# A change to a kernel

A Trainium2 kernel in raw Bass. Each change is traced through the code before it is run; then its result is given, and at the end why.

## The inputs

From the reference program:

~~~python
D_MODEL = 1024
BATCH = 1
SEQ = 256
DEPTH = 2
CHUNK = 64
D_PLE = 256
N_EVEN = (DEPTH + 1) // 2
N_ODD = DEPTH // 2
D_FF = 2816
A_HEADS = 8
A_KV_HEADS = 2
A_GROUP = A_HEADS // A_KV_HEADS
A_HEAD_DIM = 64
A_WIDTH = A_HEADS * A_HEAD_DIM
A_KV_WIDTH = A_KV_HEADS * A_HEAD_DIM
A_WINDOW = 128
A_PREV_CHUNKS = A_WINDOW // CHUNK
B_WIDTH = 512
B_BLOCKS = 8
B_BLOCK = B_WIDTH // B_BLOCKS
B_CONV = 4
RG_C = 8.0
AB_PROJ = A_WIDTH + 2 * A_KV_WIDTH + 2 * B_WIDTH
C_HEADS = 8
C_HEAD_DIM = 128
C_WIDTH = C_HEADS * C_HEAD_DIM
C_CONV = 4
C_PROJ = 4 * C_WIDTH + 2 * C_HEADS
DN_ALPHA = (2.0 * DEPTH) ** 0.25
DN_BETA = (8.0 * DEPTH) ** -0.25
LN_EPS = 1e-5
NORM_EPS = 1e-6
NEG = -1e30
GRID_W = 64
CTX_LEN = 256
HEAD_DIM = 64
A_GROUP_2 = A_HEADS // A_KV_HEADS
B_HEADS = 8
NA_ROWS = 8
NA_COLS = 16
Q_BLOCK = 128
ROPE_THETA = 10000.0
MLA_HEADS = 16
MLA_Q_LORA = 768
MLA_KV_LORA = 256
MLA_NOPE_DIM = 64
MLA_ROPE_DIM = 32
MLA_V_DIM = 64
CONV_WIDTH = 3
N_MOD = 6
EPS = 1e-6
def setup_inputs(seed=0):
    out = dict(first_inputs(seed))
    for name, value in second_inputs(seed + 1).items():
        if name != "x":
            out[name + "_2"] = value
    return out
def setup_inputs(seed=0):
    import zlib
    import numpy as np
    out = dict(_drawn_inputs(seed))
    spreads = {}
    factors = {'ple_bg': 8.0,
     'a_sinks': 8.0,
     'b_conv_b': 5.25,
     'b_ba': 8.0,
     'b_bx': 8.0,
     'c_norm_g': 8.0,
     'ctx_2': 5.83,
     'l0_q_gain_2': 8.0,
     'l0_k_gain_2': 8.0,
     'l0_rpb_2': 27.446,
     'l0_ln1_b_2': 2.795,
     'l0_conv_b_2': 8.0,
     'l0_ln2_b_2': 2.795,
     'l1_cq_gain_2': 8.0,
     'l1_ckv_gain_2': 8.0,
     'l1_w_uq_2': 5.629,
     'l1_ln1_b_2': 2.929,
     'l1_conv_b_2': 36.611,
     'l1_ln2_b_2': 2.867}
    for name, (base, spread) in spreads.items():
        noise = np.random.default_rng([zlib.crc32(name.encode()), seed]).standard_normal(out[name].shape)
        drawn = base * np.exp(spread * noise) if base else spread * noise
        out[name] = jnp.asarray(drawn.astype(out[name].dtype))
    for name, factor in factors.items():
        out[name] = (out[name] * factor).astype(out[name].dtype)
    return out
~~~

## The kernel

This version passes the check below. Parts that the changes do not touch are left out, as marked.

~~~python
from contextlib import ExitStack
import numpy as np
import concourse.bass as bass
from concourse import mybir
F32 = mybir.dt.float32
F32R = mybir.dt.float32r
ACT = mybir.ActivationFunctionType
ALU = mybir.AluOpType
AX = mybir.AxisListType
P = 128
D = 1024
KC = D // P
# ... lines 13 to 53 left out
CONSTS = [("ident", 128), ("mean", 128), ("ones", 128), ("mean64", 128), ("rot", 128),
# ... lines 55 to 86 left out
def _plan():
    raw = ffn = proj = 0
    for name, count in SECTIONS:
# ... lines 90 to 139 left out
        j0 = sum(1 for section, _ in AT if section == name)
# ... lines 141 to 153 left out
                FREED.append(("scored", 2 * (j + 1) if name == "alibi" else 12 + 4 * (j + 1)))
            else:
                raw += RAW[name][j]
                FREED.append(("raw", raw))
    first, last, both = TILE0["c_k"], TILE0["c_out"] + 8, TILE0["l0"]
    turn = {"ffn1_1": 0, "ffn2_1": 4, "l1": 0}
    gate = TILE0["ple_g_1"]
    for i in range(len(TILES)):
        name = max((k for k in reversed(TILE0) if TILE0[k] <= i), key=TILE0.get)
        if name == "ple_g_1":
            BUF.append((4, 5, 2, 3, 4, 5, 0, 1)[i - gate])
        elif first <= i < last:
            BUF.append((i - first) % 4)
        elif both <= i < both + 7 * NPAIR:
            BUF.append((i - both) % 4)
        else:
            BUF.append((i - TILE0[name] + turn[name]) % NB if name in turn else i % NB)
        PREV.append(max((j for j in range(i) if BUF[j] == BUF[i]), default=None))
NB = 6
_plan()
LNS = ["ffn1_0", "ab", "ffn2_0", "ffn1_1", "c", "ffn2_1", "l0_1x", "l0_1c", "l0_2x", "l0_2c", "l1_1", "l1_2"]
Z0 = {"ffn1_0": 0, "ab": 8, "ffn2_0": 16, "ffn1_1": 24, "c": 32, "ffn2_1": 40, "l0_1x": 48, "l0_1c": 56, "l0_2": 64,
      "l1_1": 80, "l1_2": 88}
LN_HALF = {"l0_1c": 1, "l0_2c": 1}
LN_BANKS = {"l0_1c": (0, 1), "l0_2x": (0, 1)}
# ... lines 179 to 186 stand in the diff
X_MADE = ["ffn1_0", "ffn1_1"]
LN_AB = {"ffn2_0": ("ab", 2), "ffn2_1": ("c", 10)}
X_AFTER = {"ffn1_0": "ab", "ab": "ffn2_0", "ffn2_0": "ple0", "ffn1_1": "c", "c": "ffn2_1", "ffn2_1": "ple1",
           "l0_1x": "l0_x", "l0_1c": "l0_c", "l1_1": "l1"}
FFN_LN = {"ffn1_0": "ffn1_0", "ffn2_0": "ffn2_0", "ffn1_1": "ffn1_1", "ffn2_1": "ffn2_1", "l1": "l1_2"}
ZIN = {k: i + 1 for i, k in enumerate(["ffn1_0", "ab", "ffn2_0", "ffn1_1", "c", "ffn2_1", "even", "l0_x", "l0_c",
                                       "odd", "l1"])}
XSPLITS = ["ffn1_0", "ab", "ab2", "ffn2_0", "ple0", "ffn1_1", "c", "c2", "ffn2_1", "ple1", "l0_x", "l0_c", "l1"]
ATT = [("ab", 8), ("e", 32), ("f", 16), ("m", 32)]
ATT0 = {"ab": 0, "e": 4, "f": 20, "m": 28}
class Steps:
    def __init__(self, sem, names):
        self.sem, self.names, self.done = sem, list(names), 0
    def __call__(self, name):
        assert self.names[self.done] == name, (self.names[self.done], name)
        self.done += 1
        return self.sem, 1
    def at(self, name):
        return self.sem, self.names.index(name) + 1
    def end(self):
        return self.sem, len(self.names)
def build_program(nc, wstream, params, consts, xin, cin, pin, wab, crow, out):
    with ExitStack() as top:
        pe, act, dve, pool, sp = nc.tensor, nc.scalar, nc.vector, nc.gpsimd, nc.sync
        sem = lambda name: top.enter_context(nc.semaphore(name))
# ... lines 212 to 231 left out
        Z = put("Z", [2, KC, T])
# ... lines 233 to 247 left out
        hT, sg, cg = (put(n, [4, T], over=("hsc", 4096 * i)) for i, n in enumerate(("hT", "sg", "cg")))
# ... lines 249 to 257 left out
        ps = top.enter_context(nc.psum_tensor("ps", [P, 8, 512], F32))
        def const(name):
            return CN[:, CCOL[name]:CCOL[name] + dict(CONSTS)[name]]
        def pcol(name, i=0, n=1):
            return PV[:, PCOL[name] + i:PCOL[name] + i + n]
        ident, mean, ones = const("ident"), const("mean"), const("ones")
        xs2, xo = (put(n, [KC, 2, T], F32R, ("XH", at)) for n, at in (("xs2", 16384), ("xo", 0)))
        flat = lambda buf, k: buf[:, 2 * k:2 * k + 2, :].rearrange("p a n -> p (a n)")
        row = lambda b: ps[:, b, 0:T]
        four = lambda b: ps[:, b, :].rearrange("p (u n) -> p u n", u=4)
        in_params, in_x0, in_consts, in_p, in_ctx, in_wab, out_done = (
            sem(n) for n in ("in_params", "in_x_first", "in_consts", "in_p", "in_ctx", "in_wab", "out_done"))
        in_x = [in_x0] + [sem(f"in_x_pair{q}") for q in (1, 2, 3)]
        slot_loaded = [sem(f"slot_loaded{i}") for i in range(RING)]
        high_part, low_part = sem("high_part_done"), sem("low_part_done")
        proj_done, raw_done = sem("proj_tile_done"), sem("raw_tile_done")
        gate_up_done, down_done = sem("gate_up_done"), sem("down_done")
        ada_done, in_cond = sem("ada_slot_done"), [sem("in_cond_x"), sem("in_cond_ctx")]
        x_high, x_low = sem("x_high_done"), sem("x_low_done")
        in_slot0, first_high, first_low = sem("in_slot0_first_half"), sem("first_half_high"), sem("first_half_low")
        silu_done, hidden_done = sem("silu_done"), sem("hidden_done")
        hidden_high, hidden_low = sem("hidden_high_done"), sem("hidden_low_done")
        conv_mid, conv_side = sem("conv_mid_done"), sem("conv_side_done")
        z_scaled, z_done, x_done = sem("z_scaled"), sem("z_done"), sem("x_done")
        mean_done, centred, squared, var_done = (sem(n) for n in ("mean_done", "centred", "squared", "var_done"))
        ln_done, rstd_done, z_normed, eps_set = (sem(n) for n in ("ln_done", "rstd_done", "z_normed", "eps_set"))
        z_paired_pool = sem("z_paired_by_pool")
# ... lines 285 to 290 stand in the diff
        mod_ready = sem("mod_ready")
        cond_ready = [sem("cond_x_ready"), sem("cond_ctx_ready")]
        scored, maxed, exped, normed = (sem("att_" + n) for n in ("scored", "maxed", "exped", "normed"))
        transposed, p_copied, valued, o_copied = (sem("att_" + n) for n in ("transposed", "p_copied", "valued", "o_copied"))
        sp_v, sp_a = sem("softplus_vector"), sem("softplus_scalar")
        in_order_v, in_order_a = sem("vector_in_order"), sem("scalar_in_order")
        out_even, out_odd = sem("out_even_blocks"), sem("out_odd_blocks")
        count_v, count_a = [0], [0]
        signal = {"wl": low_part, "pj": proj_done, "gu": gate_up_done, "dn": down_done, "ada": ada_done,
                  "raw": raw_done, "scored": scored}
        def vdone(ins):
            count_v[0] += 1
            ins.then_inc(in_order_v, 1)
            dve.wait_ge(in_order_v, count_v[0])
        def adone(ins):
            count_a[0] += 1
            ins.then_inc(in_order_a, 1)
            act.wait_ge(in_order_a, count_a[0])
        def slot(n):
            return ring[:, n % RING, :]
        def loaded(n):
            return slot_loaded[n % RING], 16 * (n // RING + 1)
        def tile_of(i):
            n, down, half = TILES[i]
            if down:
                return slot(n).rearrange("p (j c m) -> p j c m", j=2, m=P)[:, half, :, :]
# ... lines 317 to 346 left out
        def dve_xlow(name, src):
            k = 4 * XSPLITS.index(name)
# ... lines 349 to 353 left out
        def x_split(name):
            return x_low, 4 * (XSPLITS.index(name) + 1)
        def pe_tile(i, b, parts=None, x=xs):
            w = BUF[i]
            pe.wait_ge(low_part, i + 1)
            for c in range(KC):
                if parts is not None and c % 2 == 0:
                    pe.wait_ge(x_low, parts + c // 2 + 1)
                pe.matmul(row(b), wh[:, w, c, :], x[:, c, 0, :], start=(c == 0), stop=False)
                pe.matmul(row(b), wl[:, w, c, :], x[:, c, 0, :], start=False, stop=False)
                mm = pe.matmul(row(b), wh[:, w, c, :], x[:, c, 1, :], start=False, stop=(c == KC - 1))
            mm.then_inc(proj_done, 1)
        def pe_two_tiles(i, b, b2, parts, x=xs):
            pe.wait_ge(low_part, i + 2)
            for c in range(KC):
                if c % 2 == 0:
                    pe.wait_ge(x_low, parts + c // 2 + 1)
                for k, bank in enumerate((b, b2)):
                    w = BUF[i + k]
                    pe.matmul(row(bank), wh[:, w, c, :], x[:, c, 0, :], start=(c == 0), stop=False)
                    pe.matmul(row(bank), wl[:, w, c, :], x[:, c, 0, :], start=False, stop=False)
                    mm = pe.matmul(row(bank), wh[:, w, c, :], x[:, c, 1, :], start=False, stop=(c == KC - 1))
                    if c == KC - 1:
                        mm.then_inc(proj_done, 1)
        def x_parts(name):
            return 4 * XSPLITS.index(name)
# ... lines 380 to 418 left out
            vdone(dve.tensor_tensor(m, m, bias, ALU.add))
            for part in ones_at:
                m = MOD[:, layer, 8 * part:8 * part + 8, conds]
                dve.tensor_scalar(m, m, 1.0, None, ALU.add).then_inc(mod_ready, 1)
        def dve_adaln():
            dve_plus_bias(0, slice(0, 48), slice(0, 2), (1, 4))
            dve_plus_bias(1, slice(0, 16), slice(0, 2), (1,))
        def ln_half(name):
            return LN_HALF.get(name, 0)
        def ln_banks(name):
            return LN_BANKS.get(name, (4, 5))
        def ln_scratch(name):
            if LNS.index(name) < 6:
                return H[:, 1, 0:4, :], H[:, 0, :, :]
            return ln_sum[:, :, :], ln_sq[:, :, :]
        def ln_cols(name, c):
            n, j = LN_COLS.index(name[0:4]), ln_half(name)
            return (ln_col[:, n, k, c, j:j + 1] for k in range(2))
        def x_target(name, part, c):
            if name in ("l0_1x", "l0_1c"):
                return xc[:, ln_half(name), c, part, :]
            return xs[:, c, part, :]
        def x_whole(name, c):
            if name in ("l0_1x", "l0_1c"):
                return xc_whole[:, ln_half(name), c, 1, :]
# ... lines 444 to 451 stand in the diff
                mm = pe.matmul(row(ln_banks(name)[0]), mean, ln_scratch(name)[0][:, q, :], start=(q == 0), stop=(q == 3))
            mm.then_inc(mean_done, 1)
        def pe_variance(name):
            for q in range(4):
                pe.wait_ge(squares_paired, 4 * CENTRED.index(name) + q + 1)
                mm = pe.matmul(row(ln_banks(name)[1]), mean, ln_scratch(name)[1][:, 2 * q, :], start=(q == 0),
# ... lines 458 to 476 stand in the diff
        def pe_layer_norm(name, fill=(None, None)):
            pe_moments(name)
            for work in fill:
# ... lines 480 to 492 stand in the diff
                              ALU.add).then_inc(z_paired, 1)
        def z_pair(name, q):
            return Z[:, ln_half(name), 2 * q:2 * q + 2, :]
        def spread(a):
            return a.unsqueeze(1).broadcast_to([P, 2, T])
        def dve_centre(name, q):
            if q == 0:
                dve.wait_ge(mean_done, LNS.index(name) + 1)
            z = z_pair(name, q)
            dve.tensor_tensor(z, z, spread(row(ln_banks(name)[0])), ALU.subtract).then_inc(centred, 1)
        def dve_square_pair(name, q):
            sq = ln_scratch(name)[1]
            dve.wait_ge(squared, 4 * LNS.index(name) + q + 1)
            dve.tensor_tensor(sq[:, 2 * q, :], sq[:, 2 * q, :], sq[:, 2 * q + 1, :], ALU.add
                              ).then_inc(squares_paired if name in CENTRED else two_squares, 1)
        def dve_scaled(name, q):
            if q == 0:
                dve.wait_ge(rstd_done, LNS.index(name) + 1)
            if name in MOMENTS:
                dve.wait_ge(less_mean, 4 * MOMENTS.index(name) + q + 1)
# ... lines 513 to 518 stand in the diff
        def dve_gained(name, q):
            if q == 0:
                dve.wait_ge(rstd_done, LNS.index(name) + 1)
            dve.wait_ge(less_mean, 4 * MOMENTS.index(name) + q + 1)
            for c in (2 * q, 2 * q + 1):
                z = Z[:, 0, c, :]
                dve.scalar_tensor_tensor(z, z, pcol(LN_GB[name][0], c), rstd[:, 0:T], ALU.mult,
                                         ALU.mult).then_inc(z_gained, 1)
        def dve_low_of_gained(name, q):
            dve.wait_ge(x_high, x_parts(X_AFTER[name]) + q + 1)
            dve.wait_ge(z_gained, 8 * LNS.index(name) + 2 * q + 2)
            for c in (2 * q, 2 * q + 1):
                low = dve.scalar_tensor_tensor(xs[:, c, 1, :], Z[:, 0, c, :], pcol(LN_GB[name][1], c),
                                               xs[:, c, 0, :].bitcast(F32), ALU.add, ALU.subtract)
            low.then_inc(x_low, 1)
        def dve_x(name):
            dve.wait_ge(z_gained, 8 * LNS.index(name) + 8)
            for c in range(KC):
                dve.tensor_scalar(X[:, 0, c, :], Z[:, 0, c, :], pcol(LN_GB[name][1], c), None, ALU.add).then_inc(x_done, 1)
        def dve_modulated_low(name, q):
            k = x_parts(X_AFTER[name]) // 4 - XSPLITS.index("l0_x")
            for c in (2 * q, 2 * q + 1):
                g, b = ln_cols(name, c)
                dve.wait_ge(z_normed, 4 * LN_LATE.index(name) + q + 1)
                dve.tensor_scalar(x_whole(name, c), Z[:, ln_half(name), c, :], g, b, ALU.mult,
                                  ALU.add).then_inc(low_whole, 1)
            dve.wait_ge(x_high, x_parts(X_AFTER[name]) + q + 1)
            dve.wait_ge(low_whole, 8 * k + 2 * q + 2)
            c = slice(2 * q, 2 * q + 2)
            dve.tensor_tensor(x_target(name, 1, c), x_whole(name, c), x_target(name, 0, c).bitcast(F32),
                              ALU.subtract).then_inc(x_low, 1)
        def dve_layer_norm(name, ahead=()):
            for t in ahead[0:1]:
                dve_low(t)
            for q in range(4):
                dve_centre(name, q)
            for q in range(4):
                dve_square_pair(name, q)
            for t in ahead[1:2]:
                dve_low(t)
            dve_scaled(name, 0)
            dve_scaled(name, 1)
            if name in X_AFTER:
                dve_modulated_low(name, 0)
            dve_scaled(name, 2)
            if name in X_AFTER:
                dve_modulated_low(name, 1)
            dve_scaled(name, 3)
            if name in X_AFTER:
# ... lines 568 to 586 stand in the diff
            dve_low_of_gained(name, 1)
            dve_gained(name, 3)
            dve_low_of_gained(name, 2)
            dve_low_of_gained(name, 3)
# ... lines 591 to 597 stand in the diff
            dve_modulated_low(name, 1)
            dve_scaled(name, 3)
            dve_modulated_low(name, 2)
            dve_modulated_low(name, 3)
        def act_square(name, q):
            if name in CENTRED:
                act.wait_ge(centred, 4 * CENTRED.index(name) + q + 1)
            else:
                act.wait_ge(z_done, Z0[name] + 2 * q + 2)
            act.activation(ln_scratch(name)[1][:, 2 * q:2 * q + 2, :], z_pair(name, q), ACT.Square).then_inc(squared, 1)
        def act_factor(name):
            i, eps = LNS.index(name), int(LNS.index(name) >= 6)
            if name in CENTRED:
                act.wait_ge(var_done, i + 1)
                act.activation(lnv[:, 0:T], row(ln_banks(name)[1]), ACT.Ln, bias=ln_eps[:, eps:eps + 1]).then_inc(ln_done, 1)
            else:
                act.wait_ge(var_ready, MOMENTS.index(name) + 1)
                act.activation(lnv[:, 0:T], lnv[:, 0:T], ACT.Ln, bias=ln_eps[:, eps:eps + 1]).then_inc(ln_done, 1)
            act.wait_ge(ln_done, i + 1)
            act.activation(rstd[:, 0:T], lnv[:, 0:T], ACT.Exp, scale=-0.5).then_inc(rstd_done, 1)
        def act_x_high(name, c):
            if name in LN_GB:
                act.wait_ge(z_gained, 8 * LNS.index(name) + c + 1)
                h = act.activation(xs[:, c, 0, :], Z[:, 0, c, :], ACT.Identity, bias=pcol(LN_GB[name][1], c))
            else:
                g, b = ln_cols(name, c)
                act.wait_ge(z_normed, 4 * LN_LATE.index(name) + c // 2 + 1)
                h = act.activation(x_target(name, 0, c), Z[:, ln_half(name), c, :], ACT.Identity, scale=g, bias=b)
# ... lines 626 to 633 left out
        def act_moments(name):
            for q in range(4):
                act_square(name, q)
            act.wait_ge(mean_done, LNS.index(name) + 1)
            act.activation(rstd[:, 0:T], row(4), ACT.Square).then_inc(square_of_mean, 1)
        def x_normed(name):
            return x_done, 8 * (X_MADE.index(name) + 1)
        def act_scale(name, halves=slice(0, 1)):
            if name in X_AFTER.values():
                act.wait_ge(x_high, x_parts(name) + 4)
            act.activation(Z[:, halves, :, :], X[:, halves, :, :], ACT.Copy, scale=ALPHA).then_inc(z_scaled, 1)
        def act_residual_of_gained(name, c0, c1):
# ... lines 646 to 648 left out
            for c in range(c0, c1):
                z = act.activation(Z[:, 0, c, :], Z[:, 0, c, :], ACT.Identity, scale=ALPHA, bias=ln_eps[:, at + c:at + c + 1])
            if c1 == KC:
                z.then_inc(z_scaled, 1)
        def act_residual(name, c0=0, c1=KC):
            n, j = LN_COLS.index(name[0:4]), ln_half(name)
# ... lines 655 to 659 left out
            for c in range(c0, c1):
                z = act.activation(Z[:, j, c, :], Z[:, j, c, :], ACT.Identity, scale=ln_res[:, n, 0, c:c + 1],
# ... lines 662 to 778 left out
        def dve_ffn(f, name, src, coef, conv=None, ahead=0, after=(), beside=None):
# ... lines 780 to 800 left out
                dve.tensor_tensor(hT[:, k, :], sg[:, k, :], up, ALU.mult).then_inc(hidden_done, 1)
                dve.wait_ge(hidden_high, n + 1)
                dve.tensor_tensor(hl[:, t % 2, :], hT[:, k, :], hh[:, t % 2, :].bitcast(F32),
                                  ALU.subtract).then_inc(hidden_low, 1)
            for i in range(ahead if f else 2, 5):
                dve_low(i0 + i)
            hidden(0)
            dve_low(i0 + 5)
            for t in range(1, NT):
                if t + 1 < NT:
                    dve_low(i0 + 3 * t + 3)
                    dve_low(i0 + 3 * t + 4)
                else:
                    for i in after:
                        dve_low(i)
                hidden(t)
                if t + 1 < NT:
                    dve_low(i0 + 3 * t + 5)
                if f < 4 and (t + 1) // 2 in ADA_PAIRS:
                    dve_ada_both(f, t + 1 - 2 * ADA_PAIRS.start)
                if beside and t == 1:
                    beside()
            dve.wait_ge(z_scaled, ZIN[name])
            for c in range(KC):
                if c % 2 == 0:
                    dve.wait_ge(*((down_bank, 3 * min(f, 4) + c // 2 + 1) if c < 6 else
# ... lines 827 to 834 stand in the diff
                if t % per_slot == 0:
                    pe.wait_ge(*loaded(n))
                w = slot(n)[:, 0:kc * per_slot * M].rearrange("p (c m) -> p c m", c=kc)
                at, b = (t % per_slot) * M, bank(t)
                for c in range(kc):
                    mm = pe.matmul(ps[0:M, b, 0:N], w[:, c, at:at + M], rhs(c), start=(c == 0), stop=(c == kc - 1))
                mm.then_inc(raw_done, 1)
        def pe_tokens(w, kc, lhs, n_tt, cols, bank):
            for tt in range(n_tt):
                b = bank(tt)
                for c in range(kc):
                    mm = pe.matmul(ps[:, b, 0:cols], lhs(c, tt), w[:, c, :], start=(c == 0), stop=(c == kc - 1))
                mm.then_inc(raw_done, 1)
        def raw_tile(section, t):
            return raw_done, RAW0[section] + t + 1
        def dve_softplus(use, src, sign, dst, tmp, tmp2):
            vdone(dve.tensor_scalar(dst, src, sign, None, ALU.mult))
            vdone(dve.tensor_scalar(tmp, dst, -1.0, None, ALU.mult))
            dve.tensor_tensor(tmp, tmp, dst, ALU.min).then_inc(sp_v, 1)
            dve.wait_ge(sp_a, 2 * use + 1)
            dve.tensor_scalar(tmp2, tmp2, 1.0, None, ALU.add).then_inc(sp_v, 1)
            dve.wait_ge(sp_a, 2 * use + 2)
            vdone(dve.tensor_scalar(dst, dst, 0.0, None, ALU.max))
            vdone(dve.tensor_tensor(dst, dst, tmp, ALU.add))
        def act_softplus(use, tmp, tmp2):
# ... lines 860 to 976 left out
        ab_xb, ab_bg = put("ab_xb", [4, T], over=("Z", 8192)), put("ab_bg", [4, T], over=("Z", 12288))
        ab_tr, ab_ti = put("ab_tr", [4, T], over=("H", 8192)), put("ab_ti", [4, T], over=("H", 12288))
        ab_bx = put("ab_bx", [4, T + 3], over=("H", 0))
        ab_la, ab_a, ab_m1 = (put(n, [4, T], over=("hsc", 4096 * i)) for i, n in enumerate(("ab_la", "ab_a", "ab_m1")))
        ab_nsink = ab_cols[:, 0:8]
        ab_hba, ab_hbx, ab_sp, ab_e1, ab_c4, ab_e2 = (ab_cols[:, 8 + 4 * j:12 + 4 * j] for j in range(6))
        ab_pb = [put(f"ab_pb{j}", [1024], over=(b, at)) for j, (b, at) in enumerate((("xs", 0), ("xs", 4096), ("H", 0)))]
# ... lines 984 to 1006 left out
        att_ab = dict(name="ab", n=4, G=4, scores=ab_scores, pb=ab_pb, pt=ab_pt,
# ... lines 1008 to 1010 left out
        def pe_mixer_ab():
# ... lines 1012 to 1018 left out
            pe_two_tiles(t0, 0, 1, x_parts("ab"))
# ... lines 1020 to 1036 left out
            for n in range(KC):
                i, c = TILE0["ab_out"] + n, (n + 4) % KC
                pe.wait_ge(x_low, 4 * XSPLITS.index("ab2") + n // 2 + 1)
# ... lines 1040 to 1050 left out
        def act_mixer_ab():
# ... lines 1052 to 1056 left out
            act_scale("ab")
            for t in range(12):
# ... lines 1059 to 1065 left out
                if t >= 8:
                    act.wait_ge(*tile_done(t0 + t))
                    act.activation(ab_q[:, t - 8, :], row(t % 4), ACT.Copy, scale=0.125).then_inc(ab_out_a, 1)
# ... lines 1069 to 1083 left out
            act.activation(ab_k[:, :], row(0), ACT.Copy).then_inc(ab_out_a, 1)
# ... lines 1085 to 1109 left out
        def dve_mixer_ab():
# ... lines 1111 to 1131 left out
            for t in range(12):
# ... lines 1133 to 1138 left out
                if t < 8:
                    dve.wait_ge(*tile_done(t0 + t))
                    dst = ab_bx[:, t, 3:T + 3] if t < 4 else ab_bg[:, t - 4, :]
                    dve.tensor_copy(dst, row(t % 4)).then_inc(ab_out_v, 1)
# ... lines 1143 to 1162 left out
            t1, k = TILE0["ab_out"], 4 * XSPLITS.index("ab2")
# ... lines 1164 to 1169 left out
            for t in range(4):
                s = dve.tensor_tensor_scan(ab_tr[:, t, :], ab_a[:, t, :], ab_m1[:, t, :], 0.0, ALU.mult, ALU.add)
            vdone(s)
            def recurrence_out():
                dve.scalar_tensor_tensor(z, bg, 0.5, tr, ALU.mult, ALU.mult).then_inc(*lru_v("y"))
            def y_low(n, q):
                c = slice(2 * q, 2 * q + 2)
                dve.wait_ge(x_high, k + n + 1)
                dve.tensor_tensor(xs[:, c, 1, :], ab_y[:, c, :], xs[:, c, 0, :].bitcast(F32),
                                  ALU.subtract).then_inc(x_low, 1)
            def recurrence_low():
                y_low(0, 2)
                y_low(1, 3)
            idle = lambda: None
            dve_attention(att_ab, beside=[recurrence_out, idle, recurrence_low, idle, lambda: dve_low(t1 + 2),
                                   lambda: dve_low(t1 + 3)])
            for q in range(2):
                y_low(2 + q, q)
                dve_low(t1 + 4 + 2 * q)
                dve_low(t1 + 5 + 2 * q)
            for i in tiles("ffn2_0"):
                dve_low(i)
            dve.wait_ge(z_scaled, ZIN["ab"])
            for c in range(KC):
                if c % 2 == 0:
# ... lines 1195 to 1202 stand in the diff
            if section in SPLIT:
                dve.wait_ge(*tile_done(TILE0[section] + t))
            else:
                dve.wait_ge(*raw_tile(section, 8 * half + t))
            z = Z[:, half, t, :]
            dve.scalar_tensor_tensor(z, row(t % 4), coef, z, ALU.mult, ALU.add).then_inc(z_done, 1)
        ple_th = put("ple_th", [8, T], over=("Z", 8192))
        ple_pp = put("ple_pp", [8, T], over=("free", 512))
        ple_hb = put("ple_hb", [2, 8], over=("free", 0))
        ple_sum = sem("ple_summed")
        PLE_BANK = (2, 3, 0, 1)
        def pe_ple_proj(i, part):
            n = AT[f"ple_p_{i}", 0]
            if part == 0:
                pe.wait_ge(*loaded(n))
            w = slot(n).rearrange("p (c m) -> p c m", c=2)
            for t in range(4 * part, 4 * part + 4):
                for c in range(2):
                    mm = pe.matmul(ps[:, (6, 7, 0, 1)[t // 2], (t % 2) * T:(t % 2 + 1) * T], w[:, c, t * P:(t + 1) * P],
                                   PT_[:, i, c, :], start=(c == 0), stop=(c == 1), skip_group_check=True)
                mm.then_inc(raw_done, 1)
        def act_ple_proj(i, part):
            for k in (2 * part, 2 * part + 1):
                act.wait_ge(*raw_tile(f"ple_p_{i}", 2 * k + 1))
                act.activation(flat(ple_pp, k), ps[:, (6, 7, 0, 1)[k], :], ACT.Copy, scale=0.5).then_inc(ple_proj, 1)
# ... lines 1228 to 1234 left out
        def act_ple(i):
# ... lines 1236 to 1245 left out
            for t in range(8):
                act.wait_ge(*tile_done(t0 + t))
                act.activation(ple_th[:, t, :], row(PLE_BANK[t % 4]), ACT.Tanh, scale=0.5,
# ... lines 1249 to 1265 left out
        def dve_ple(i):
# ... lines 1267 to 1276 left out
            dve.wait_ge(z_gained, 8 * LNS.index(name) + 8)
            if i == 1:
                dve_adaln()
            for t in range(8):
# ... lines 1281 to 1286 left out
                dve.scalar_tensor_tensor(X[:, 0, t, :], Z[:, 0, t, :], pcol(LN_GB[name][1], t), ple_th[:, t, :], ALU.add,
# ... lines 1288 to 1324 left out
        c_q, c_k, c_v = (put(n, [8, T], over=(b, 8192)) for n, b in (("c_q", "X"), ("c_k", "Z"), ("c_v", "H")))
# ... lines 1326 to 1331 left out
        LT, Y, PT1 = (put(n, [2, 8, CH], over=("hsc", 4096 * i)) for i, n in enumerate(("c_LT", "c_Y", "c_PT1")))
        E, M, Tm, L64 = L, P0, PT1, LT
        S = [None, put("c_S1", [8, P], over=("big", 40960)), put("c_S2", [8, P], over=("big", 45056)),
             put("c_S3", [8, P], over=("hsc", 0))]
# ... lines 1336 to 1353 left out
        c_gate_p = Steps(sem("c_gate_tensor"), ["cum", "D0", "D1"] + [f"eg{n}" for n in range(4)] + ["sum"])
# ... lines 1355 to 1360 left out
        both = lambda *names: [(n, g) for n in names for g in G2]
# ... lines 1362 to 1378 left out
        c_o_a = Steps(sem("c_out_scalar"), [f"sq{c}" for c in range(4)] + [x for c in range(4) for x in (f"ln{c}", f"rn{c}")])
        c_o_v = Steps(sem("c_out_vector"), [f"r{c}" for c in range(4)] + [f"z{n}" for n in range(4)])
        def pe_mixer_c():
# ... lines 1382 to 1419 left out
            def weights_w(g):
                for h in range(8):
                    for k, r in enumerate(RS):
# ... lines 1423 to 1467 left out
            def mean_of_squares(c, b):
                pe.wait_ge(c_qsq, 4)
                pe.wait_ge(*c_o_a.at(f"sq{c}"))
# ... lines 1471 to 1500 left out
            for n, r in enumerate(RS):
# ... lines 1502 to 1505 left out
            for n, r in enumerate(RS):
# ... lines 1507 to 1516 left out
            k_squares(range(4, 8)).then_inc(*c_gate_p("sum"))
# ... lines 1518 to 1606 left out
        def act_mixer_c():
            t0 = TILE0["c_k"]
            def tap(t):
                act.wait_ge(*tile_done(t0 + t))
                act.activation(c_tile(t), row(t % 2), ACT.Copy, scale=pcol("c_cw", 72 + c_channel(t))).then_inc(c_tap, 1)
# ... lines 1612 to 1621 left out
            def square_o(c, b):
                act.wait_ge(*c_o_p.at(f"o{c}"))
                act.activation(o_sq[:, c, :, :], heads_of(b), ACT.Square, scale=P ** -0.5).then_inc(*c_o_a(f"sq{c}"))
# ... lines 1625 to 1684 left out
            act.wait_ge(*c_gate_p.at("sum"))
# ... lines 1686 to 1744 left out
            for k, r in enumerate(RS):
# ... lines 1746 to 1749 left out
            def z_tile(t):
                act.wait_ge(*tile_done(t0 + 24 + t))
                act.activation(c_z[:, t, :], row(C_LATE.get(24 + t, t % 2)), ACT.Silu).then_inc(c_z_a, 1)
# ... lines 1753 to 1799 left out
        def dve_mixer_c():
            t0 = TILE0["c_k"]
            def convolve(t):
                x, y = row(t % 2), c_tile(t)
# ... lines 1804 to 1866 left out
            def o_low(k):
                dve.wait_ge(x_high, 4 * XSPLITS.index("c2") + k + 1)
# ... lines 1869 to 1991 left out
            for k, r in enumerate(RS):
# ... lines 1993 to 2030 left out
            for t in range(8):
                dve_add_branch("c_out", "c", t, 1.0)
                if t % 2:
                    dve_pair("c", t // 2)
# ... lines 2035 to 2038 left out
        e_qA, e_qB, e_kB, e_vB = (put("e_" + n, s, over=("big", 8192 * i)) for i, (n, s) in enumerate(
# ... lines 2040 to 2317 left out
        f_hidden = [put(f"f_hidden{k}", [n, 2, T], over=(b, at)) for k, (n, b, at) in enumerate(
# ... lines 2319 to 2324 left out
        F0, G0 = TILE0["l0"], NT * FFNS.index("l0")
# ... lines 2326 to 2474 left out
        def act_modulated(name, c):
            g, b = ln_cols(name, c)
            act.wait_ge(z_normed, 4 * LN_LATE.index(name) + c // 2 + 1)
            act.activation(H[:, ln_half(name), c, :], Z[:, ln_half(name), c, :], ACT.Identity, scale=g,
                           bias=b).then_inc(h_made, 1)
        def dve_last_branch(j, o):
            y = ps[:, o, j * T:(j + 1) * T] if o < 4 else ps[:, 4 + 2 * j + (o - 4) // 2, (o % 2) * T:(o % 2 + 1) * T]
            z = Z[:, j, o, :]
            dve.scalar_tensor_tensor(z, y, MOD[:, 0, 40 + o, j:j + 1], z, ALU.mult, ALU.add).then_inc(z_done, 1)
        def dve_both_ffn():
            def branch(j, t):
                name = ("l0_1x", "l0_1c")[j]
                dve_add_branch("l0_out", name, t, MOD[:, 0, 16 + t, j:j + 1], j)
                if t % 2:
                    dve_pair(name, t // 2)
# ... lines 2490 to 2496 left out
            for q in range(4):
                dve_square_pair("l0_1x", q)
# ... lines 2499 to 2570 left out
            for m in range(1, 2 * NPAIR):
# ... lines 2572 to 2581 left out
                if m in (5, 6):
                    dve_pair("l0_2x", m - 5, z + 2 * (m - 4))
                k = m - NPAIR
                if k == 0:
# ... lines 2586 to 2588 left out
                    dve_pair("l0_2x", 2, z + 10)
# ... lines 2590 to 2592 left out
                    dve_pair("l0_2x", 3, z + 12)
# ... lines 2594 to 2596 left out
                if k in (3, 4):
                    dve_square_pair("l0_2x", 2 * k - 6)
                    dve_square_pair("l0_2x", 2 * k - 5)
                if 6 <= k < 10:
                    dve_scaled("l0_2x", k - 6)
            dve_pair("l0_2c", 0, z + 6)
            dve_pair("l0_2c", 1, z + 8)
# ... lines 2604 to 2606 left out
            dve_pair("l0_2c", 2, z + 14)
# ... lines 2608 to 2610 left out
            dve_pair("l0_2c", 3, z + 16)
# ... lines 2612 to 2644 left out
        m_wh = [put(f"m_wh{n}", [SLOT], F32R, at) for n, at in enumerate(
# ... lines 2646 to 2684 left out
        def pe_odd_mixer():
            pe.wait_ge(h_made, KC)
            half, both = lambda c: H[:, 0, c, :], lambda c: H[:, :, c, :]
            def total(sq, n, N, b, name):
                for c in range(n):
                    mm = pe.matmul(ps[:, b, 0:N], ones, sq[:, c, :], start=(c == 0), stop=(c == n - 1))
# ... lines 2691 to 2769 left out
        def act_odd_mixer():
# ... lines 2771 to 2776 left out
            for t in range(6):
                act.wait_ge(raw_done, R_IN + t + 1)
                act.activation(m_cq_sq[:, t, :], row(t % 4), ACT.Square)
                act.activation(m_cq[:, t, :], row(t % 4), ACT.Copy).then_inc(*m_a(f"cq{t}"))
# ... lines 2781 to 2809 left out
            for t in range(4):
                act.wait_ge(*raw_tile("l1_uq", 8 + t))
                act.activation(m_qr[:, t, :], row(t % 4), ACT.Copy, scale=m_scale).then_inc(*m_a(f"qr{t}"))
# ... lines 2813 to 2826 left out
        def dve_odd_mixer():
            dve_layer_norm("l0_2c")
            for c in range(KC):
                g, b = ln_cols("l0_2c", c)
                dve.wait_ge(z_normed, 4 * LN_LATE.index("l0_2c") + c // 2 + 1)
                dve.tensor_scalar(H[:, 1, c, :], Z[:, 1, c, :], g, b, ALU.mult, ALU.add).then_inc(h_made, 1)
            for i, (name, dst, N, n, gain) in enumerate((("cq", m_cq, T, 6, "cq_gain"),
                                                         ("ckv", m_ckv, 2 * T, 2, "ckv_gain"))):
                dve.wait_ge(*m_p.at(f"sum{i}"))
# ... lines 2836 to 2894 left out
            for t in range(8):
# ... lines 2896 to 2898 left out
                if t % 2:
                    dve_pair("l1_1", t // 2)
        def tiles(section):
            return TILE0[section], TILE0[section] + 1
        def pe_program():
            fill = (lambda: pe_busy(9, 6), None)
            for i in range(2):
# ... lines 2906 to 2911 left out
                pe_layer_norm(("ab", "c")[i], fill)
# ... lines 2913 to 2920 left out
            pe_layer_norm("l1_2")
        def act_program():
# ... lines 2923 to 2926 left out
            act_layer_norm("ab")
# ... lines 2928 to 2947 left out
            act_moments("l1_2")
            act_factor("l1_2")
            for c in range(0, KC, 2):
                act.wait_ge(z_normed, 4 * LN_LATE.index("l1_2") + c // 2 + 1)
                act.activation(X[:, 0, c, :], Z[:, 0, c, :], ACT.Identity, scale=pcol("l1_ln2g", c),
                               bias=pcol("l1_ln2b", c)).then_inc(out_even, 1)
        def dve_program():
            dve.memset(ln_eps[:, 0:1], 1e-5)
            dve.memset(ln_eps[:, 1:2], 1e-6).then_inc(eps_set, 1)
            def scaled_biases():
                dve.wait_ge(in_params, 16)
                for name, at in LN_AB.values():
                    dve.tensor_scalar(ln_eps[:, at:at + KC], pcol(LN_GB[name][1], 0, KC), ALPHA, None, ALU.mult
                                      ).then_inc(eps_set, 1)
            half = lambda c: 0.5
            dve_ffn(0, "ffn1_0", X[:, 0], half, after=tiles("ab_in"), beside=scaled_biases)
            dve.wait_ge(in_consts, 16)
            dve_norm_to_parts("ffn1_0")
            dve_mixer_ab()
            dve_norm_to_parts("ab")
            dve_ffn(1, "ffn2_0", None, half, ahead=2, after=tiles("ple_g_0"))
            dve_norm_to_parts("ffn2_0")
            dve_ple(0)
            dve_ffn(2, "ffn1_1", X[:, 0], half, ahead=4, after=tiles("c_k"))
            dve_norm_to_parts("ffn1_1")
            dve_mixer_c()
            dve_norm_to_parts("c")
            dve_ffn(3, "ffn2_1", None, half, ahead=2, after=tiles("ple_g_1"))
            dve_norm_to_parts("ffn2_1")
            dve_ple(1)
            dve_even_mixer()
            dve_both_ffn()
            dve_odd_mixer()
# ... lines 2981 to 2987 stand in the diff
                dve.wait_ge(z_normed, 4 * LN_LATE.index("l1_2") + q + 1)
# ... lines 2989 to 3001 stand in the diff
                if q % 2:
                    half = slice(SLOT // 2 * (q // 2), SLOT // 2 * (q // 2 + 1))
                    src = wstream[bass.ds(LOADS[0], 1), :, half].rearrange("a p n -> p (a n)")
                    sp.dma_start(slot(0)[:, half], src).then_inc(slot_loaded[0] if q == 3 else in_slot0, 16)
            for n, r in enumerate(LOADS):
                if n == 0:
                    continue
                if n >= RING:
                    name, value = FREED[n - RING]
                    sp.wait_ge(signal[name], value)
                src = wstream[bass.ds(r, 1), :, :].rearrange("a p n -> p (a n)")
                sp.dma_start(slot(n), src).then_inc(slot_loaded[n % RING], 16)
            for q in range(4):
                sp.wait_ge(out_even, q + 1)
                sp.wait_ge(out_odd, q + 1)
                sp.dma_start(out[:, 2 * q:2 * q + 2, :], X[:, 0, 2 * q:2 * q + 2, :]).then_inc(out_done, 16)
            sp.wait_ge(out_done, 64)
        pe_program()
        act_program()
        dve_program()
        pool_program()
        sp_program()
def _features(w):
    return w.reshape(w.shape[0] // P, P, w.shape[1]).transpose(1, 0, 2)
def _slots(dst, w, width):
# ... lines 3027 to 3068 left out
def _consts():
# ... lines 3070 to 3076 left out
    put("mean", np.full((P, P), 1.0 / D))
# ... lines 3078 to 3095 left out
def _layout(x):
# ... lines 3097 to 3160 left out
    both = np.stack([x["c_2"][0], x["c_ctx_2"]])
# ... lines 3162 to 3166 left out
    for which, name in enumerate(("b_wa", "b_wx")):
# ... lines 3168 to 3184 left out
~~~

## The check

Each version is built for the chip and then run in the instruction-level simulator with its race detector on. The run must end, and the outputs must be finite and agree with the reference within bounds. A version can fail by a data race, a semaphore race, a deadlock, NaN or inf, wrong values, a read of memory that it has not written, or a refusal by the build. The simulator fills memory that was never written with NaN and refuses most reads of bytes that still belong to an earlier tile.

## Change 1, to the kernel above

~~~diff
--- before.py
+++ after.py
@@ -179,8 +179,11 @@
 LN_LATE = LNS[6:]
 C_LATE = {31: 5}
 POOLED = ["ffn1_0", "ab", "ffn2_0", "ffn1_1", "ffn2_1", "l1_2"]
-PAIR0 = {name: sum(1 if k in POOLED else 4 for k in LNS[0:i]) for i, name in enumerate(LNS)}
+PAIR0 = {name: sum(2 if k in POOLED else 4 for k in LNS[0:i]) for i, name in enumerate(LNS)}
 MOMENTS = LNS[0:6] + LNS[10:12]
+POOL_SQUARES = {name: 2 if name in POOLED else 3 for name in MOMENTS}
+SQUARE0 = {name: sum(POOL_SQUARES[k] for k in MOMENTS[0:i]) for i, name in enumerate(MOMENTS)}
+TWO0 = {name: sum(4 - POOL_SQUARES[k] for k in MOMENTS[0:i]) for i, name in enumerate(MOMENTS)}
 CENTRED = LNS[6:10]
 LN_GB = {name: (f"ln_g{k // 3}{k % 3}", f"ln_b{k // 3}{k % 3}") for k, name in enumerate(LNS[0:6])}
 LN_COLS = ["l0_1", "l0_2", "l1_1"]
@@ -285,6 +288,7 @@
         z_paired, squares_paired, down_bank = sem("z_paired"), sem("squares_paired"), sem("down_bank_done")
         ab_bank = sem("ab_out_bank_done")
         ln_cols_made, h_made, low_whole = sem("ln_columns_made"), sem("h_made"), sem("low_whole")
+        squares_pooled = sem("two_squares_summed_by_pool")
         two_squares, square_of_mean, var_ready, less_mean, z_gained = (
             sem(n) for n in ("two_squares_summed", "square_of_mean", "variance_ready", "less_mean", "z_gained"))
         ple_proj, ple_gate, x_ple, ple_bias = (sem(n) for n in ("ple_proj", "ple_gate", "x_ple", "ple_bias"))
@@ -444,8 +448,12 @@
             return xs_whole[:, c, 1, :]
         def paired(name, q):
             if name in POOLED:
-                return (z_paired_pool, 3 * POOLED.index(name) + q + 1) if q < 3 else (z_paired, PAIR0[name] + 1)
+                return (z_paired_pool, 2 * POOLED.index(name) + q + 1) if q < 2 else (z_paired, PAIR0[name] + q - 1)
             return z_paired, PAIR0[name] + q + 1
+        def squares(name, q):
+            if q < POOL_SQUARES[name]:
+                return squares_pooled, SQUARE0[name] + q + 1
+            return two_squares, TWO0[name] + q - POOL_SQUARES[name] + 1
         def pe_mean(name):
             for q in range(4):
                 pe.wait_ge(*paired(name, q))
@@ -458,19 +466,21 @@
                                stop=(q == 3))
             mm.then_inc(var_done, 1)
         def pe_moments(name):
-            i, (sums, sq) = LNS.index(name), ln_scratch(name)
-            for q in range(4):
+            sums, sq = ln_scratch(name)
+            def sum_of_pair(q):
                 pe.wait_ge(*paired(name, q))
-                mm = pe.matmul(row(4), mean, sums[:, q, :], start=(q == 0), stop=(q == 3))
-                if q < 2:
-                    pe.wait_ge(squared, 4 * i + q + 1)
-                    for c in (2 * q, 2 * q + 1):
-                        pe.matmul(row(5), mean, sq[:, c, :], start=(c == 0), stop=False)
-            mm.then_inc(mean_done, 1)
-            for q in (2, 3):
-                pe.wait_ge(two_squares, 2 * MOMENTS.index(name) + q - 1)
-                mm = pe.matmul(row(5), mean, sq[:, 2 * q, :], start=False, stop=(q == 3))
-            mm.then_inc(var_done, 1)
+                return pe.matmul(row(4), mean, sums[:, q, :], start=(q == 0), stop=(q == 3))
+            def sum_of_squares(q):
+                pe.wait_ge(*squares(name, q))
+                return pe.matmul(row(5), mean, sq[:, 2 * q, :], start=(q == 0), stop=(q == 3))
+            sum_of_pair(0)
+            sum_of_pair(1)
+            sum_of_squares(0)
+            sum_of_pair(2)
+            sum_of_pair(3).then_inc(mean_done, 1)
+            sum_of_squares(1)
+            sum_of_squares(2)
+            sum_of_squares(3).then_inc(var_done, 1)
         def pe_busy(n, b):
             for _ in range(n):
                 pe.matmul(row(b), ident, CN[:, CCOL["cosA"]:CCOL["cosA"] + T], start=True, stop=True, skip_group_check=True)
@@ -480,13 +490,16 @@
                 if work:
                     work()
         def pool_pairs(name):
-            for q in range(3):
+            sums, sq = ln_scratch(name)
+            for q in range(2 if name in POOLED else 0):
                 pool.wait_ge(z_done, Z0[name] + 2 * q + 2)
-                pool.tensor_tensor(ln_scratch(name)[0][:, q, :], Z[:, 0, 2 * q, :], Z[:, 0, 2 * q + 1, :],
+                pool.tensor_tensor(sums[:, q, :], Z[:, 0, 2 * q, :], Z[:, 0, 2 * q + 1, :],
                                    ALU.add).then_inc(z_paired_pool, 1)
+            for q in range(POOL_SQUARES[name]):
+                pool.wait_ge(squared, 4 * LNS.index(name) + q + 1)
+                pool.tensor_tensor(sq[:, 2 * q, :], sq[:, 2 * q, :], sq[:, 2 * q + 1, :],
+                                   ALU.add).then_inc(squares_pooled, 1)
         def dve_pair(name, q, count=None):
-            if name in POOLED and q < 3:
-                return
             j = ln_half(name)
             dve.wait_ge(z_done, Z0[name] + 2 * q + 2 if count is None else count)
             dve.tensor_tensor(ln_scratch(name)[0][:, q, :], Z[:, j, 2 * q, :], Z[:, j, 2 * q + 1, :],
@@ -513,6 +526,10 @@
             z = z_pair(name, q)
             dve.tensor_tensor(z, z, spread(rstd[:, 0:T]), ALU.mult).then_inc(z_normed, 1)
         def dve_less_mean(name, q):
+            if q == 0:
+                dve.wait_ge(mean_done, LNS.index(name) + 1)
+                if name in POOLED:
+                    dve.wait_ge(z_paired_pool, 2 * POOLED.index(name) + 2)
             dve.wait_ge(squared, 4 * LNS.index(name) + q + 1)
             z = z_pair(name, q)
             dve.tensor_tensor(z, z, spread(row(4)), ALU.subtract).then_inc(less_mean, 1)
@@ -568,19 +585,18 @@
                 dve_modulated_low(name, 2)
                 dve_modulated_low(name, 3)
         def dve_moments(name):
-            i = MOMENTS.index(name)
-            dve_square_pair(name, 2)
-            dve_square_pair(name, 3)
-            dve.wait_ge(square_of_mean, i + 1)
+            for q in range(POOL_SQUARES[name], 4):
+                dve_square_pair(name, q)
             dve_less_mean(name, 0)
+            dve_less_mean(name, 1)
+            dve.wait_ge(square_of_mean, MOMENTS.index(name) + 1)
             dve.wait_ge(var_done, LNS.index(name) + 1)
             dve.tensor_tensor(lnv[:, 0:T], row(5), rstd[:, 0:T], ALU.subtract).then_inc(var_ready, 1)
-            dve_less_mean(name, 1)
             dve_less_mean(name, 2)
+            dve_less_mean(name, 3)
         def dve_norm_to_parts(name):
             dve_moments(name)
             dve_gained(name, 0)
-            dve_less_mean(name, 3)
             dve_low_of_gained(name, 0)
             dve_gained(name, 1)
             dve_gained(name, 2)
@@ -591,7 +607,6 @@
         def dve_norm_to_modulated(name):
             dve_moments(name)
             dve_scaled(name, 0)
-            dve_less_mean(name, 3)
             dve_modulated_low(name, 0)
             dve_scaled(name, 1)
             dve_scaled(name, 2)
@@ -827,8 +842,8 @@
                                   (down_done, NT * (min(f, 4) + 1))))
                 y, z = ps[:, c // 2, (c % 2) * T:(c % 2 + 1) * T], Z[:, 0, c, :]
                 dve.scalar_tensor_tensor(z, y, coef(c), z, ALU.mult, ALU.add).then_inc(z_done, 1)
-                if c % 2 and name in FFN_LN:
-                    dve_pair(FFN_LN[name], c // 2)
+            for q in (2, 3) if name in FFN_LN else ():
+                dve_pair(FFN_LN[name], q)
         def pe_raw_tiles(section, first, n_tiles, kc, rhs, N, bank, per_slot=2, M=P):
             for t in range(n_tiles):
                 n = AT[section, first + t // per_slot]
@@ -1195,8 +1210,8 @@
                     dve.wait_ge(*((ab_bank, c // 2 + 1) if c < 6 else tile_done(t1 + 7)))
                 zc = Z[:, 0, c, :]
                 dve.tensor_tensor(zc, zc, ps[:, c // 2, (c % 2) * T:(c % 2 + 1) * T], ALU.add).then_inc(z_done, 1)
-                if c % 2:
-                    dve_pair("ab", c // 2)
+            for q in (2, 3):
+                dve_pair("ab", q)
         def dve_add_branch(section, name, t, coef, half=0):
             if t == 0:
                 dve.wait_ge(z_scaled, ZIN[{"l0_1x": "even", "l0_1c": "even", "l1_1": "odd"}.get(name, name)])
@@ -2981,7 +2996,6 @@
             dve_norm_to_modulated("l1_1")
             dve_ffn(5, "l1", None, lambda c: MOD[:, 1, 40 + c, 0:1], conv=1, ahead=2)
             dve_moments("l1_2")
-            dve_less_mean("l1_2", 3)
             for q in range(4):
                 c = 2 * q + 1
                 dve_scaled("l1_2", q)
@@ -2989,13 +3003,14 @@
                 dve.tensor_scalar(X[:, 0, c, :], Z[:, 0, c, :], pcol("l1_ln2g", c), pcol("l1_ln2b", c), ALU.mult,
                                   ALU.add).then_inc(out_odd, 1)
         def pool_program():
-            for name in POOLED[:-1]:
+            for name in MOMENTS[:-2]:
                 pool_pairs(name)
             pool.wait_ge(*m_v_.at("k_rope"))
             for h in range(0, MLA_H, 4):
                 pool.tensor_copy(m_k[NOPE:NOPE + ROPE, h:h + 4, :],
                                  m_kr[0:ROPE, :].unsqueeze(1).broadcast_to([ROPE, 4, 2 * T])).then_inc(k_spread, 1)
-            pool_pairs(POOLED[-1])
+            for name in MOMENTS[-2:]:
+                pool_pairs(name)
         def sp_program():
             for q in range(4):
                 sp.dma_start(X[:, 0, 2 * q:2 * q + 2, :], xin[:, 2 * q:2 * q + 2, :]).then_inc(in_x[q], 16)
~~~

### Trace

1. Hunks.
- H1: `PAIR0` counts 2 per pooled name; adds `POOL_SQUARES`, `SQUARE0`, `TWO0`.
- H2: semaphore `squares_pooled`.
- H3: `paired` splits at q<2; new `squares`.
- H4: `pe_moments` reordered; banks 4, 5; reads `sq[:, 2q, :]` only.
- H5: `pool_pairs` sums 2 pairs of `Z`, then sums squares in place; `dve_pair` loses its early return.
- H6: `dve_less_mean(name, 0)` waits `mean_done`, `z_paired_pool`.
- H7: `dve_moments` reordered, holds all four `dve_less_mean`.
- H8, H9, H12: the outer `dve_less_mean(name, 3)` calls go.
- H10, H11: `dve_pair` for q=2,3 after the `z_done` loops.
- H13: `pool_program` runs over `MOMENTS`.

2. `z_paired` counts. `PAIR0`: ffn1_0 0, ab 2, ffn2_0 4, ffn1_1 6, c 8, ffn2_1 12, l0_1x 14, l0_1c 18, l0_2x 22, l0_2c 26, l1_1 30, l1_2 34. Pooled names get two `dve_pair` calls (H10, H11), the others four. ffn1_0: q=2 waits 1, q=3 waits 2. c waits 9..12. l1_2 waits 35, 36. Could the lost early return let another caller add increments? The remaining printed callers name c, l0_* and l1_1, none pooled. The `l0` FFN name is not in `FFN_LN`. Counts agree.

3. `z_paired_pool`: 2 per pooled name, `2 * POOLED.index + q + 1` gives 1,2 for ffn1_0, 9,10 for ffn2_1, 11,12 for l1_2. For c and l1_1 the loop is `range(0)`. Every target is reached.

4. Square counts, in `MOMENTS` order. `POOL_SQUARES`: 2,2,2,2,3,2,3,2. `SQUARE0`: 0,2,4,6,8,11,13,16, total 18. `TWO0`: 0,2,4,6,8,9,11,12, total 14. For c, PE waits `squares_pooled` 9,10,11 and `two_squares` 8+3-3+1=9; VectorE's only pair for c, q=3, is increment 9. For l1_2: pool 17,18 and VectorE 13,14. Each semaphore has one incrementing engine, running names in the same order as the offsets. Every q in 0..3 is summed once, so `mean` times four pair sums covers all 8 chunks.

5. Deadlock, ffn1_0. ScalarE squares wait `z_done` 2,4,6,8. Pool: sums on `z_done` 2,4, then squares on `squared` 1,2. VectorE: eight `z_done`, `dve_pair` 2,3, square pairs on `squared` 3,4, then `mean_done`. PE needs pool sums 0,1, pool square 0, VectorE pairs 2,3; none depends on anything VectorE issues later. `square_of_mean` follows `mean_done`; `var_done` needs pool square 1 and VectorE squares 2,3, issued earlier. No cycle. For c the pool needs `squared` 17..19 only.

6. Pool order at the end: ffn2_1, `k_rope` copies, l1_1, l1_2. `k_rope` is a VectorE step of the odd mixer, and l1_1's squares need `z_done` from the end of `dve_odd_mixer`. The order matches the data flow.

7. New pool access to `sq`. Operands are SBUF fp32 from partition 0 (`H[:, 0]` or `ln_sq`), legal on GpSimd. `pool.wait_ge(squared, 4 * LNS.index(name) + q + 1)` follows the ScalarE write of chunks 2q, 2q+1; l1_1 gives 41..43. The Trainium skill, "GPSIMD Engine Reference", warns that consecutive Pool instructions are no barrier between cores. The neighbours here write `H[:, 1, 0:2]`, `H[:, 0, 0]`, `H[:, 0, 2]`, and none reads what a neighbour wrote. VectorE touches `sq` chunks 4..7 meanwhile, disjoint. Later users of `H` come after `var_done`, which sits on a matmul behind the `squares_pooled` waits.

8. `dve_less_mean` overwrites `Z` pair q. Readers before it: ScalarE square q, closed by `dve.wait_ge(squared, ...)`; pool sums, closed by the new `z_paired_pool` wait; VectorE's own `dve_pair` reads, closed by `mean_done`, since PE waited `z_paired` before the matmul that carries it. The removed `square_of_mean` wait had implied `mean_done`; H6 states it directly. The `lnv` subtraction still waits `square_of_mean` and `var_done` before reading `rstd` and bank 5.

9. Bank 4, two readers. ScalarE in `act_moments`: `act.wait_ge(mean_done, ...)`, then `act.activation(rstd[:, 0:T], row(4), ACT.Square)`. VectorE in `dve_less_mean`: `dve.tensor_tensor(z, z, spread(row(4)), ALU.subtract)`. Before the change `dve.wait_ge(square_of_mean, i + 1)` stood ahead of `dve_less_mean(name, 0)`, so ScalarE's read had completed. Now q=0 and q=1 are issued ahead of that wait. Does anything else order them? For ffn1_0 VectorE has waited `squared` 4 and `mean_done` 1; ScalarE has issued square 3 and waits `mean_done` 1. Both are released by the same increment, and no semaphore passes between them until `square_of_mean`, which now follows both VectorE reads. Both read bank 4 on all 128 partitions. The Trainium skill, "PSUM — Partial Sum Buffer", states that two engines on one bank and quadrant at once raise a collision error, ScalarE read against VectorE read included, and that colliding readers mostly get wrong data. The suspicion stays open: the bank 4 accesses are unordered at the first layer norm and at every `MOMENTS` name that uses `act_moments`. The body of `act_layer_norm` is left out; `act_moments("l1_2")` is printed, and `square_of_mean` has no other printed source. Whether the simulator's detector reports two reads is not something the Trainium skill says; the check lists a bank conflict among its races.

10. Bank 5 and PE. While both engines read bank 4, PE writes only `row(5)` in `sum_of_squares(1..3)`. The same page states that matmuls complete in program order, so `mean_done` covers the four bank 4 writes. Each bank has `start=True` once, at q=0, and a start clears only its own bank's bits, so the interleaved groups accumulate correctly. Bank 5's first write comes after `paired(name, 1)`, one pair later than before.

11. Moved `dve_pair`: waits `z_done` Z0+6 and Z0+8 on its own engine's writes, so the read follows completion. It writes `sums[:, 2]`, newly from VectorE, and `sums[:, 3]`; q=2 is issued after all eight `z_done` instructions, later than the pool's former write.

12. `less_mean` still rises four times per name in order 0..3; `dve_gained` and `dve_scaled` wait `4 * MOMENTS.index + q + 1`. q=3 now precedes `dve_gained(name, 0)` and needs `squared` 4, already met. Pairs 2 and 3 read bank 4 after `square_of_mean`. No values change beyond rounding, and no space is added beyond one semaphore; the semaphore total cannot be formed from the printed lines.

13. Weighing. Counts, liveness, SBUF ordering and arithmetic close in steps 2 to 8 and 10 to 12. The one open finding is step 9: moving `dve.wait_ge(square_of_mean, ...)` below two `dve_less_mean` calls leaves ScalarE and VectorE reading bank 4 with nothing between them, from ffn1_0 on. The lack of ordering holds on every schedule. The forecast is a PSUM bank conflict there; a pass remains possible if read-against-read goes unreported.

Verdict before the run: it fails with a data race (chance of passing: 40 in 100).

### Result

The version failed with a data race.

~~~text
PsumBankConflict: PSUM bank conflict (core 0): DVE READ(ps) and the earlier Activation READ(ps) both use PSUM bank 4, partitions 0-31, and nothing orders them: the earlier instruction is Activation instruction #131 and engine DVE is only synchronized with Activation instructions through #130.
Prior Instruction I-16786 : ACT Activation wait:S[mean_done]>=1 out=[dt.float32@rstd_69_set:[[512, 128], [1, 256]]] in=[dt.float32@ps_set+2048:[[4096, 128], [1, 256]], 0, 1, 0] func=ActivationFunctionType.Square  update:S[square_of_mean]++1
Current Instruction I-20398 : DVE TensorTensor wait:S[squared]>=1 out=[dt.float32@Z_55_set:[[4096, 128], [1, 512]]] in=[dt.float32@Z_55_set:[[4096, 128], [1, 512]], dt.float32@ps_set+2048:[[4096, 128], [0, 2], [1, 256]]] op=AluOpType.subtract  update:S[less_mean]++1
~~~

## Trying a fix

Step 9 found it: the message's Activation #131 is the `ACT.Square` on `row(4)`, the DVE instruction `dve_less_mean("ffn1_0", 0)` (`squared` >= 1). The repair waits `square_of_mean` once, ahead of both early calls, covering every `MOMENTS` name; `dve_centre` has no such ScalarE reader.

~~~diff
--- before.py
+++ after.py
@@ -588,7 +588,7 @@
             for q in range(POOL_SQUARES[name], 4):
                 dve_square_pair(name, q)
+            dve.wait_ge(square_of_mean, MOMENTS.index(name) + 1)
             dve_less_mean(name, 0)
             dve_less_mean(name, 1)
-            dve.wait_ge(square_of_mean, MOMENTS.index(name) + 1)
             dve.wait_ge(var_done, LNS.index(name) + 1)
             dve.tensor_tensor(lnv[:, 0:T], row(5), rstd[:, 0:T], ALU.subtract).then_inc(var_ready, 1)
~~~

Every VectorE read of bank 4 now follows completion of ScalarE's square. That square needs only `z_done` and `mean_done`, and PE's `mean_done` needs no `dve_less_mean`, so no cycle arises. Counts and space stay unchanged. The remaining risk is a second fault behind the first: Pool's new sums in `H` or `ln_sq`, or a bank user in left-out lines. The counts and orders checked make that unlikely. Chance of passing: 87 in 100.

The patched version passed the check.

The pass confirms that one early `square_of_mean` wait cures the fault in the simulator (not run on a chip). The forecast's "Every VectorE read of bank 4" is too wide: `dve_centre("l0_1x", q)` reads it without that wait. The try's "has no such ScalarE reader" rests partly on the left-out `act_layer_norm`. The `mean_done` wait inside `dve_less_mean` stays, now implied.

## Why change 1 failed

The rule is from the Trainium skill, "PSUM — Partial Sum Buffer": two engines must not touch one bank and quadrant at once, reads against reads included. In the earlier kernel `dve.wait_ge(square_of_mean, i + 1)` ahead of `dve_less_mean(name, 0)` kept the two readers apart. `mean_done` could not replace it, since that increment releases both. By that page a chip would raise the collision error, and colliding readers mostly get wrong data when the reads overlap (not run).

The trace in hindsight. Step 9 decided it. One clause of step 9 is false: the check's list names a data race but no bank conflict, so nothing printed before the run said that such a conflict would count as one. Step 1 numbers thirteen hunks where the diff has twelve; its H7 and H8 stand in one. Step 7 lists its writes only for names with two pool squares in `H`: for c and l1_1 the pool also sums square pair 2 into chunk 4, and VectorE touches only chunks 6 and 7, so its conclusion that they are disjoint still holds. Step 10 is wrong that PE writes only `row(5)` while both engines read bank 4: for ab and c the fill `pe_busy(9, 6)` follows `pe_moments` with no wait and may run then, but it writes bank 6, so bank 4 is untouched. The message settles the doubt of steps 9 and 13: the detector reports a read against a read. It also confirms that `act_moments` runs for ffn1_0, which step 9 inferred past the left-out `act_layer_norm`. Step 2 rested on left-out lines for other `dve_pair` callers, step 6 on where `k_rope` is signalled, step 7 on later users of `H`, and step 11 argued the `sums[:, 2]` write only from its being later than before. The patched version keeps those lines, and also the new place of the second and fourth `dve_less_mean`, so its pass supports them in the simulator only. The trace named no second fault, and the run of the patched version showed none.

To carry over. When a wait is moved later or swapped for an upstream semaphore, check whether it also separated two engines' accesses, reads included, to one PSUM bank and quadrant. Waiting on the producer alone releases both readers together.
